# A change to a kernel

A Trainium2 kernel in raw Bass. Each change is traced through the code before it is run; then its result is given, and at the end why.

## The inputs

From the reference program:

~~~python
D_MODEL = 1024
BATCH = 1
SEQ = 128
DEPTH = 2
DEC_BATCH = 1
DEC_SEQ = 256
PAST_LEN = 128
GRID_W = 64
HEAD_DIM = 64
FOURIER_CH = D_MODEL // 4
FOURIER_GROUPS = 4
FOURIER_GW = FOURIER_CH // FOURIER_GROUPS
NA_DIM = D_MODEL - FOURIER_CH
NA_HEADS = NA_DIM // HEAD_DIM
NA_MAX_ROWS = 8
NA_COLS = 16
EVEN_IN = FOURIER_CH + 3 * NA_DIM
POOL_WINDOWS = (2, 4, 8, 16)
POOL_CH = D_MODEL // 4
POOL_GW = POOL_CH // len(POOL_WINDOWS)
RWKV_DIM = D_MODEL - POOL_CH
RWKV_HEADS = RWKV_DIM // HEAD_DIM
DECAY_LORA = 64
ICLR_LORA = 64
GATE_LORA = 128
RWKV_IN = 3 * RWKV_DIM + 2 * DECAY_LORA + 2 * ICLR_LORA + GATE_LORA
ODD_IN = POOL_CH + RWKV_IN
RW_SPLITS = (RWKV_DIM, 2 * RWKV_DIM, 3 * RWKV_DIM, 3 * RWKV_DIM + DECAY_LORA, 3 * RWKV_DIM + 2 * DECAY_LORA,
             3 * RWKV_DIM + 2 * DECAY_LORA + ICLR_LORA, 3 * RWKV_DIM + 2 * DECAY_LORA + 2 * ICLR_LORA)
D_FF = 2816
N_EXPERTS = 8
TOP_K = 2
D_FF_EXPERT = 1408
N_EVEN = (DEPTH + 1) // 2
N_ODD = DEPTH // 2
~~~

The reference program's inputs, by name, type and shape:

~~~text
x_prompt: float32 [1, 128, 1024]
x_sample: float32 [1, 256, 1024]
cache_na_k: float32 [1, 1, 128, 12, 64]
cache_na_v: float32 [1, 1, 128, 12, 64]
state_wkv: float32 [1, 1, 2, 12, 64, 64]
c: float32 [1, 1024]
c_ctx: float32 [1024]
mod_w: float32 [2, 1024, 6144]
mod_b: float32 [2, 6144]
norm_mix: float32 [2, 1024]
norm_ffn: float32 [2, 1024]
norm_final: float32 [1024]
na_w_in: float32 [1, 1024, 2560]
fourier_w: float32 [1, 4, 64, 64]
na_rel_bias: float32 [1, 12, 15, 31]
na_w_out: float32 [1, 1024, 1024]
ffn_w_gate: float32 [1, 1024, 2816]
ffn_w_up: float32 [1, 1024, 2816]
ffn_w_down: float32 [1, 2816, 1024]
rw_w_in: float32 [1, 1024, 2944]
pool_w: float32 [1, 4, 64, 64]
pool_scale: float32 [1, 256]
shift_mu: float32 [1, 2, 2688]
decay_w0: float32 [1, 2, 768]
decay_up: float32 [1, 2, 64, 768]
iclr_a0: float32 [1, 2, 768]
iclr_up: float32 [1, 2, 64, 768]
gate_up: float32 [1, 128, 768]
k_k: float32 [1, 768]
k_a: float32 [1, 768]
r_k: float32 [1, 12, 64]
gn_w: float32 [1, 768]
gn_b: float32 [1, 768]
rw_w_out: float32 [1, 1024, 1024]
router_w: float32 [1, 1024, 8]
router_b: float32 [1, 8]
moe_w_gate: float32 [1, 8, 1024, 1408]
moe_w_up: float32 [1, 8, 1024, 1408]
moe_w_down: float32 [1, 8, 1408, 1024]
~~~

## The kernel

This version passes the check below. Parts that the changes do not touch are left out, as marked.

~~~python
import math
from contextlib import ExitStack
import concourse.bass as bass
from concourse import mybir
F32 = mybir.dt.float32
F32R = mybir.dt.float32r
I32 = mybir.dt.int32
ALU = mybir.AluOpType
ACT = mybir.ActivationFunctionType
AX = mybir.AxisListType
P = 128
D = 1024
KT = D // P
SEQ, DEC = 128, 256
TOK = SEQ + DEC
TT = TOK // P
BANK = 512
HD = 64
PAIRS = 6
GRID_W, ROWS, WIN = 64, 4, 16
BIAS_ROW, BIAS_HEAD = 31, 15 * 31
FF = 2816
FFE = 1408
NE = 8
C = 64
NCH = TOK // C
RMS_EPS, GN_EPS, L2_EPS = 1e-6, 64e-5, 1e-12
DECAY = math.exp(-0.5)
LEVELS = (2, 4, 8, 16, 32)
MAX_ITEMS = 13
ITEM_COLS = 16
POOL_WINDOWS = (2, 4, 8, 16)
CONSTS = {}
# ... lines 34 to 39 left out
N_CONSTS = _at
def steps(names):
    names = list(names)
    place = {name: i for i, name in enumerate(names)}
    assert len(place) == len(names)
    given = []
    def inc(name):
        assert place[name] == len(given) % len(names), name
        given.append(name)
        return 1
    def at(name, j=0):
        return j * len(names) + place[name] + 1
    return inc, at
class Core:
    def __init__(self, nc, I, O):
        self.nc, self.I, self.O = nc, I, O
def build(nc, I, O):
    with ExitStack() as whole:
        R = Core(nc, I, O)
        R.sem = lambda name: whole.enter_context(nc.semaphore(name))
        R.passed = R.sem("wait_passed")
        R.sb = lambda name, shape, dt=F32: whole.enter_context(nc.sbuf_tensor(name, shape, dt))
        R.PS = whole.enter_context(nc.psum_tensor("banks", [P, 8, BANK], F32))
        R.B = [R.PS[:, i, :] for i in range(8)]
        R.X = R.sb("residual", [P, TT, D])
        R.HT = R.sb("normed_by_channel", [P, KT, TOK])
        R.ident = R.sb("identity", [P, P])
        R.spot = R.sb("spot", [P, 8])
        R.scale_col = R.sb("scale_columns", [P, 4, KT, 2])
        R.shift_col = R.sb("shift_columns", [P, 4, KT, 2])
        R.VT = R.sb("parameter_columns", [P, 50])
        R.ffn_gate = R.sb("ffn_gate_rows", [P, 2, D])
        R.cond = R.sb("silu_cond", [P, KT, 32])
        R.bias_rows = nc.dram_tensor("bias_rows", [P, 12 * 2 * ROWS * GRID_W], F32).ap()
        R.bias_spread = R.sem("bias_spread")
        R.x_loaded, R.mod_small = R.sem("x_loaded"), R.sem("mod_small_loaded")
        R.mod_loaded = [R.sem(f"mod_w_loaded{s}") for s in range(10)]
# ... lines 77 to 83 left out
def local(R):
    stack = ExitStack()
    return stack, lambda name, shape, dt=F32: stack.enter_context(R.nc.sbuf_tensor(name, shape, dt))
def tables_for(R, function, place):
    R.nc.scalar.activation(R.spot[:, place:place + 1], R.spot[:, 0:1], function)
def const(R, name):
    a, b = CONSTS[name]
    return R.I["consts"][:, a:b]
# ... lines 92 to 114 left out
            def _(dve):
                nc.vector.memset(R.spot[:, :], 1.0)
                nc.vector.memset(R.cond[:, :, :], 0.0).then_inc(cleared, 1)
            @block.tensor
            def _(pe):
                pe.wait_ge(load_rows, 7 * 16)
                pe.wait_ge(load_const, 16)
                nc.tensor.transpose(R.B[0][:, 0:50], rows[:, :], R.ident[0:50, 0:50]).then_inc(turned, 1)
            @block.scalar
            def _(act):
                act.wait_ge(turned, 1)
                nc.scalar.activation(R.VT[:, :], R.B[0][:, 0:50], ACT.Copy).then_inc(copied, 1)
                act.wait_ge(cleared, 1)
                nc.scalar.activation(R.cond[:, :, 0], R.B[0][:, 0:8], ACT.Silu)
                nc.scalar.activation(R.cond[:, :, 1], R.B[0][:, 8:16], ACT.Silu)
def modulation_buffers(R, sb):
    R.mod_w = sb("mod_w_slots", [P, len(R.mod_loaded), 2048])
    R.mod_bias, R.mod_pick = sb("mod_bias_row", [1, 3, 2048]), sb("pick", [P, 2, P])
def modulation_rows(R, sp):
    sp.dma_start(R.mod_bias[0:1, :, :], R.I["mod_b"][0:1, :].rearrange("a (g n) -> a g n", g=3)).then_inc(R.mod_small, 16)
    sp.dma_start(R.mod_pick[:, :, :], const(R, "pick").rearrange("p (c n) -> p c n", c=2)).then_inc(R.mod_small, 16)
def modulation_loads(R, sp, chunks):
    for u in chunks:
        g, k = divmod(u, KT)
        s = u % len(R.mod_loaded)
        sp.dma_start(R.mod_w[:, s, :], R.I["mod_w"][0, k * P:(k + 1) * P, g * 2048:(g + 1) * 2048]).then_inc(R.mod_loaded[s], 16)
def modulation(R, ahead):
    nc = R.nc
    stack, sb = local(R)
    with stack:
        W = R.mod_w
        bias, pick, small = R.mod_bias, R.mod_pick, R.mod_small
        one = sb("mod_one", [1, 32])
        M = sb("mod_rows", [P, 3, BANK])
# ... lines 149 to 161 left out
            def _(sp):
                for u in range(SLOTS, 3 * KT):
                    sp.wait_ge(used, u - SLOTS + 1)
                    modulation_loads(R, sp, [u])
                ahead(sp)
                sp.wait_ge(R.x_loaded, 32)
# ... lines 168 to 232 left out
def second_modulation(R):
    nc = R.nc
    stack, sb = local(R)
    with stack:
# ... lines 237 to 240 left out
        A = R.mod_sums
# ... lines 242 to 260 left out
            def _(act):
                for i in range(0, 8, 2):
                    _, c, to, h = gates[i]
                    act.wait_ge(pe_done, pe_at(f"gate{i}"))
                    nc.scalar.activation(to[:, c, h * BANK:(h + 1) * BANK], R.B[i][:, :], ACT.Copy)
# ... lines 266 to 279 left out
def normed(R, n, ahead=None):
    nc = R.nc
    stack, sb = local(R)
    with stack:
        XN = sb(f"scaled{n}", [P, TT, D])
# ... lines 285 to 293 left out
                def _(sp):
                    ahead(sp)
# ... lines 296 to 311 left out
            def _(dve):
                dve.wait_ge(act_done, act_at("squares"))
                nc.vector.tensor_scalar(ms[:, :], ss[:, :], 1.0 / D, RMS_EPS, ALU.mult, ALU.add).then_inc(dve_done, dve_inc("mean"))
                dve.wait_ge(act_done, act_at("root"))
                nc.vector.reciprocal(rs[:, :], rt[:, :]).then_inc(dve_done, dve_inc("rstd"))
                dve.wait_ge(dve_done, dve_at("rstd"))
                nc.vector.tensor_scalar(XN[:, 1, :], R.X[:, 1, :], rs[:, 1:2], None, ALU.mult).then_inc(dve_done, dve_inc("scaled1"))
                for k in range(1, KT, 2):
                    dve.wait_ge(turned, k + 1)
                    for c, cols in ((0, slice(0, SEQ)), (1, slice(SEQ, TOK))):
                        nc.vector.tensor_scalar(R.HT[:, k, cols], R.B[k][:, cols], R.scale_col[:, n, k, c:c + 1],
                                                R.shift_col[:, n, k, c:c + 1], ALU.mult, ALU.add)
            @block.tensor
            def _(pe):
                pe.wait_ge(act_done, act_at("scaled2"))
                pe.wait_ge(dve_done, dve_at("scaled1"))
                for k in range(KT):
                    for t in range(TT):
                        mm = nc.tensor.transpose(R.B[k][:, t * P:(t + 1) * P], XN[:, t, k * P:(k + 1) * P], R.ident[:, :])
                    mm.then_inc(turned, 1)
def layer0(R):
    whole, sb = local(R)
# ... lines 334 to 351 left out
                    def first_pair(sp):
                        for m in range(3):
                            qkv_load(R, sp, m, 0)
                        ctx_k_load(R, sp, 0)
                        ctx_v_load(R, sp, 0)
                    fourier(R, ahead=first_pair)
                    attention(R, ahead=lambda sp: mixed_loads(R, sp, R.I["na_w_out"][0]))
                    def first_tiles(sp):
                        for p in range(2):
                            dense_loads(R, sp, p, p * P)
# ... lines 362 to 369 left out
def fourier_buffers(R, sb):
    R.f_w = sb("fourier_w_in", [P, KT, 256])
    R.f_tables = sb("dft_channels", [P, 256]), sb("dft_latent", [P, 4, DEC]), sb("dft_prompt", [P, 2, SEQ])
    R.f_w_in, R.f_tables_in = R.sem("fw_in"), R.sem("fw_tables")
def fourier_loads(R, sp):
    dc, ds, dp = R.f_tables
    sp.dma_start(R.f_w[:, :, :], R.I["na_w_in"][0].rearrange("(k p) n -> p k n", p=P)[:, :, 0:256]).then_inc(R.f_w_in, 16)
    sp.dma_start(dc[:, :], const(R, "dft_c")).then_inc(R.f_tables_in, 16)
    sp.dma_start(ds[:, :, :], const(R, "dft_s").rearrange("p (a n) -> p a n", a=4)).then_inc(R.f_tables_in, 16)
    sp.dma_start(dp[:, :, :], const(R, "dft_p").rearrange("p (a n) -> p a n", a=2)).then_inc(R.f_tables_in, 16)
def fourier(R, ahead):
    nc = R.nc
    stack, sb = local(R)
    with stack:
        W, (dc, ds, dp) = R.f_w, R.f_tables
        GW = sb("group_w", [P, 2, P])
        fT = sb("fourier_in", [P, 2, TOK])
        XCS = sb("channel_dft", [P, TT, 2, 256])
# ... lines 388 to 395 left out
            def _(dve):
                nc.vector.memset(GW[:, :, :], 0.0).then_inc(zero, 1)
            @block.sync
            def _(sp):
                sp.wait_ge(zero, 1)
                for g in range(4):
                    sp.dma_start(GW[64 * (g % 2):64 * (g % 2) + 64, g // 2, 64 * (g % 2):64 * (g % 2) + 64],
                                 R.I["fourier_w"][0, g]).then_inc(gw, 16)
                ahead(sp)
            @block.gpsimd
            def _(pool):
                rows_of = R.bias_rows.rearrange("(a c) (h t r k) -> a t h c r k", a=2, h=12, t=2, r=ROWS)
                for i in range(ROWS):
                    for r in range(ROWS):
                        src = bass.AP(R.I["na_rel_bias"].tensor, (7 - i + r) * BIAS_ROW + 15,
                                      [[BIAS_HEAD, 12], [-1, GRID_W], [1, GRID_W]])
                        pool.dma_start(rows_of[i % 2, i // 2, :, :, r, :], src).then_inc(R.bias_spread, 16)
# ... lines 413 to 456 left out
def attention_buffers(R, sb):
    R.qkv_w, R.ctx_k, R.ctx_v = sb("qkv_w", [P, 3, KT, P]), sb("ck", [P, P]), sb("cv", [P, P])
    R.qkv_in = [R.sem(f"{m}_w_loaded") for m in "qkv"]
    R.ctx_k_in, R.ctx_v_in = R.sem("ctx_k_loaded"), R.sem("ctx_v_loaded")
def qkv_load(R, sp, m, c):
    w_in = R.I["na_w_in"][0].rearrange("(k p) n -> p k n", p=P)
    sp.dma_start(R.qkv_w[:, m, :, :], w_in[:, :, 256 + 768 * m:1024 + 768 * m][:, :, bass.ds(c, P)]).then_inc(R.qkv_in[m], 16)
def ctx_k_load(R, sp, c):
    sp.dma_start(R.ctx_k[:, :], R.I["cache_na_k"][0, 0].rearrange("n h d -> n (h d)")[:, bass.ds(c, P)]).then_inc(R.ctx_k_in, 16)
def ctx_v_load(R, sp, c):
    sp.dma_start(R.ctx_v[:, :], R.I["cache_na_v"][0, 0].rearrange("n h d -> n (h d)")[:, bass.ds(c, P)]).then_inc(R.ctx_v_in, 16)
def attention(R, ahead):
    nc = R.nc
    stack, sb = local(R)
    with stack:
        W, ck, cv = R.qkv_w, R.ctx_k, R.ctx_v
        qT, kT = sb("qT", [P, TOK]), sb("kT", [P, TOK])
        V = sb("v", [P, TT, P])
# ... lines 475 to 477 left out
        S = sb("scores", [P, 2, TOK])
        Pn = sb("probs", [P, 2, TOK])
        PT = sb("probs_T", [P, 2, TOK])
# ... lines 481 to 495 left out
        def bias_loads(sp, j):
            sp.dma_start(bias[:, :, :, :], R.bias_rows.rearrange("p (j n) -> p j n", j=PAIRS)[:, bass.ds(j, 1), :]
                         .rearrange("p a (h t n) -> p (a h) t n", h=2, t=2)).then_inc(b_loaded, 16)
# ... lines 499 to 528 left out
            def _(pool):
                with pool.Fori(0, PAIRS) as j:
                    pool.wait_ge(dve_done, dve_at("kp", j))
                    pool.dma_start(nk[:, bass.ds(j * P, P)], kp[:, :]).then_inc(stored, 16)
                    pool.dma_start(nv[:, bass.ds(j * P, P)], V[:, 0, :]).then_inc(stored, 16)
                pool.wait_ge(stored, 32 * PAIRS)
# ... lines 535 to 557 left out
                    def scores(u):
                        h, t = units[u]
                        rows = slice(64 * h, 64 * h + 64)
                        if u >= 2:
                            pe.wait_ge(dve_done, dve_at(f"s{u - 2}", j))
                        if t == 0:
                            mm = nc.tensor.matmul(R.B[u % 2][:, 0:SEQ], qT[rows, 0:SEQ], kT[rows, 0:SEQ], start=True, stop=True)
                        else:
                            q = qT[rows, t * P:(t + 1) * P]
                            nc.tensor.matmul(R.B[u % 2][:, 0:DEC], q, kT[rows, SEQ:TOK], start=True, stop=True)
                            mm = nc.tensor.matmul(R.B[u % 2][:, DEC:TOK], q, ckT[rows, :], start=True, stop=True)
                        mm.then_inc(pe_done, pe_inc(f"s{u}"))
# ... lines 570 to 649 left out
                    def weighed(u):
                        n = SEQ if units[u][1] == 0 else TOK
                        dve.wait_ge(act_done, act_at(f"exp{u}", j))
                        nc.vector.reciprocal(inv[:, u:u + 1], tot[:, u:u + 1]).then_inc(dve_done, dve_inc(f"inv{u}"))
                        dve.wait_ge(dve_done, dve_at(f"inv{u}", j))
                        nc.vector.tensor_scalar(Pn[:, u % 2, 0:n], Pn[:, u % 2, 0:n], inv[:, u:u + 1], None, ALU.mult).then_inc(dve_done, dve_inc(f"p{u}"))
# ... lines 656 to 660 left out
def mixed_buffers(R, sb, l):
    R.w_out, R.w_out_in = sb(f"w_out{l}", [P, KT, D]), [R.sem(f"w_out{l}_{q}") for q in range(4)]
def mixed_loads(R, sp, w_out):
    for q in range(4):
        sp.dma_start(R.w_out[:, 2 * q:2 * q + 2, :], w_out[2 * q * P:(2 * q + 2) * P, :].rearrange("(k p) n -> p k n", p=P))\
            .then_inc(R.w_out_in[q], 16)
def mixed(R, l, ahead):
    nc = R.nc
    stack, sb = local(R)
    with stack:
        W, loaded = R.w_out, R.w_out_in
        Y = sb(f"gated{l}", [P, 6, BANK])
# ... lines 673 to 675 left out
            def _(sp):
                ahead(sp)
            @block.tensor
            def _(pe):
                for t in range(TT):
                    for h in range(2):
                        for k in range(KT):
                            if t == 0 and h == 0 and k % 2 == 0:
                                pe.wait_ge(loaded[k // 2], 16)
                            mm = nc.tensor.matmul(R.B[2 * t + h][:, :], R.MT[:, k, t * P:(t + 1) * P], W[:, k, h * BANK:(h + 1) * BANK],
                                                  start=(k == 0), stop=(k == KT - 1))
                        mm.then_inc(done, 1)
            @block.scalar
            def _(act):
                tables_for(R, ACT.Sqrt, 1)
            @block.vector
            def _(dve):
                for u in range(6):
                    t, h = divmod(u, 2)
                    dve.wait_ge(done, u + 1)
                    nc.vector.tensor_tensor(Y[:, u, :], R.B[u][:, :], R.mix_gate[:, min(t, 1), h * BANK:(h + 1) * BANK], ALU.mult)\
                        .then_inc(gated, 1)
            @block.gpsimd
            def _(pool):
                for u in range(6):
                    t, h = divmod(u, 2)
                    x = R.X[:, t, h * BANK:(h + 1) * BANK]
                    pool.wait_ge(gated, u + 1)
                    nc.gpsimd.tensor_tensor(x, x, Y[:, u, :], ALU.add)
def dense_buffers(R, sb):
    R.gu_w, R.gu_in = sb("gate_up_w", [P, 2, 2, KT, P]), [R.sem(f"gate_up_loaded{p}") for p in range(2)]
def dense_loads(R, sp, p, c):
    for m, name in enumerate(("ffn_w_gate", "ffn_w_up")):
        w = R.I[name][0].rearrange("(k p) n -> p k n", p=P)
        sp.dma_start(R.gu_w[:, p, m, :, :], w[:, :, bass.ds(c, P)]).then_inc(R.gu_in[p], 16)
def dense_ffn(R):
    nc = R.nc
    stack, sb = local(R)
    NF = FF // P
    with stack:
        W, loaded = R.gu_w, R.gu_in
        G = sb("hidden", [P, NF, TOK])
        sil = sb("silu", [P, 2, TOK])
        ND = 3
        WD = sb("down_w", [P, ND, 2, D])
        Y = sb("ffn_gated", [P, 6, BANK])
        MW = sb("next_mod_w", [P, 3, 2 * D])
# ... lines 723 to 730 left out
            def _(sp):
                with sp.Fori(0, NF // 2 - 1) as i:
                    c = sp.snap(i * (2 * P) + 2 * P)
                    for p in range(2):
                        sp.wait_ge(tile_done, 2 * i + p + 3)
                        dense_loads(R, sp, p, c + p * P)
# ... lines 737 to 782 left out
            def _(act):
                act.sem_inc(gate_free, 2)
                with act.Fori(0, NF // 2) as i:
                    for p in range(2):
                        act.wait_ge(tile_done, 2 * i + p + 3)
                        act.wait_ge(up_free, 2 * i + p + 1)
                        nc.scalar.activation(sil[:, p, :], R.B[2 * p][:, 0:TOK], ACT.Silu).then_inc(gate_free, 1)
# ... lines 790 to 794 left out
                def gated_tiles(i):
                    for p in range(2):
                        dve.wait_ge(gate_free, 2 * i + p + 3)
                        nc.vector.tensor_tensor(G[:, :, :].rearrange("p f n -> p (f n)")[:, bass.ds(i * (2 * TOK) + p * TOK, TOK)],
                                                sil[:, p, :], R.B[2 * p + 1][:, 0:TOK], ALU.mult).then_inc(up_free, 1)
# ... lines 800 to 822 left out
        R.MT = sb("mixed_by_channel1", [P, KT, TOK])
# ... lines 824 to 834 left out
PARAMS = ("w0_f", "w0_b", "a0_f", "a0_b", "k_k", "k_a", "r_k", "gn_w", "gn_b", "prev_r", "prev_k", "prev_v",
          "next_r", "next_k", "next_v", "self_r", "self_k", "self_v", "half_w0_f", "half_w0_b", "half_a0_f", "half_a0_b",
          "one_less_k_a")
N_PARAMS = len(PARAMS)
PAD = 16
PADDED = PAD + SEQ + PAD + DEC + PAD
LINE = TOK + 3
STREAMS = ((0, SEQ, 0), (SEQ, TOK, 1))
def pool_lora(R, ahead):
    nc = R.nc
    stack, sb = local(R)
    with stack:
        W = sb("pool_lora_w", [P, KT, 640])
# ... lines 848 to 850 left out
        GW = sb("pool_w_pairs", [P, 2, P])
# ... lines 852 to 868 left out
                def put(a):
                    nonlocal q
                    n = a.shape[0] // P
                    sp.dma_start(rows[q:q + n, :], a.rearrange("(r p) -> r p", p=P)).then_inc(r_in, 16)
                    q += n
# ... lines 874 to 976 left out
CHAINS = [(1, 0, [2, 3, 4, 5], 3), (1, 1, [5, 4, 3, 2], 3), (0, 0, [0, 1], 0), (0, 1, [1, 0], 0)]
SLOTS = 8
CHAIN_STEPS = [(s, n) for s in range(4) for n, ch in enumerate(CHAINS) if s < len(ch[2])]
def before_slot(d, chunk):
    return next(first + chunks.index(chunk) for _, dr, chunks, first in CHAINS if dr == d and chunk in chunks)
def scan_buffers(R, sb):
    R.rkv_w, R.lora_up, R.state_in = sb("rkv_w", [P, 3, KT, P]), sb("lora_up", [P, 3, P]), sb("state_in", [HD, 2, 2, HD])
    R.scan_masks, R.same_head, R.chunk_starts = sb("scan_masks", [P, 2, 8, P]), sb("same_head", [P, P]), sb("chunk_starts", [P, TOK])
    R.rk_w_in, R.v_w_in, R.lora_up_in, R.state_in_loaded, R.scan_consts_in = (
        R.sem(n) for n in ("rk_w_in", "v_w_in", "lora_up_in", "state_in_loaded", "scan_consts_in"))
def rkv_loads(R, q, c, ms):
    w_dram = R.I["rw_w_in"][0].rearrange("(k p) n -> p k n", p=P)
    for m in ms:
        q.dma_start(R.rkv_w[:, m, :, :], w_dram[:, :, 256 + 768 * m:1024 + 768 * m][:, :, bass.ds(c, P)]).then_inc(R.rk_w_in if m < 2 else R.v_w_in, 16)
def pair_loads(R, q, c, h):
    ups = [R.I[n][0].rearrange("d l n -> (d l) n") for n in ("decay_up", "iclr_up")] + [R.I["gate_up"][0]]
    for m in range(3):
        q.dma_start(R.lora_up[:, m, :], ups[m][:, bass.ds(c, P)]).then_inc(R.lora_up_in, 16)
    st_in = R.I["state_wkv"][0, 0].rearrange("d h v k -> v d h k")
    for d in range(2):
        q.dma_start(R.state_in[:, d, :, :], st_in[:, d, bass.ds(h, 2), :]).then_inc(R.state_in_loaded, 16)
def scan_loads(R, sp):
    rkv_loads(R, sp, 0, range(3))
    pair_loads(R, sp, 0, 0)
    sp.dma_start(R.scan_masks[:, :, :, :], const(R, "masks").rearrange("p (d i n) -> p d i n", d=2, i=8)).then_inc(R.scan_consts_in, 16)
    sp.dma_start(R.same_head[:, :], const(R, "halves")).then_inc(R.scan_consts_in, 16)
    sp.dma_start(R.chunk_starts[:, :], const(R, "chunk")).then_inc(R.scan_consts_in, 16)
def rwkv(R):
    nc = R.nc
    stack, sb = local(R)
    with stack:
        W, up, s0, masks, halves, chunk = R.rkv_w, R.lora_up, R.state_in, R.scan_masks, R.same_head, R.chunk_starts
# ... lines 1009 to 1015 left out
        ET = sb("chunk_decay", [P, 2, NCH])
# ... lines 1017 to 1021 left out
        TM = sb("token_major", [P, TT, 7, P])
        LB = TM[:, 0, 0:3, :].rearrange("p q n -> p (q n)")
        AT, Q1, BT, Q2, T, TI, XM = (sb(n, [P, TT, 4, P]) for n in ("A_T", "Q1_T", "B_T", "Q2_T", "inv", "inv_T", "masked"))
        BV = km[:, :, :].rearrange("p a n -> p (a n)").rearrange("p (t q n) -> p t q n", t=TT, q=4)
        U = nka[:, :, :].rearrange("p a n -> p (a n)").rearrange("p (t d h n) -> p t d h n", t=TT, d=2, h=2)
        NN = T[:, :, :, :].rearrange("p t q n -> p (t q n)")[:, 0:TT * 4 * HD].rearrange("p (t q n) -> p t q n", t=TT, q=4)
        MX = E3[:, :, :].rearrange("p a n -> p (a n)").rearrange("p (t d n) -> p t d n", t=TT, d=2)
        ST = sb("states", [P, 2, SLOTS, HD])
        OS, so = E4[:, 0, :], sb("state_out", [HD, 2, P])
        rk, bonus, y = D0, D1, mid
        B = R.B
        w_in, wv_in, up_in, s_in, c_in, stored = R.rk_w_in, R.v_w_in, R.lora_up_in, R.state_in_loaded, R.scan_consts_in, R.sem("state_stored")
        NL = len(LEVELS)
# ... lines 1035 to 1037 left out
        RAW_BANK = (6, 7, 0)
# ... lines 1039 to 1067 left out
        of = lambda name, par=par: par[:, PARAMS.index(name):PARAMS.index(name) + 1]
# ... lines 1069 to 1107 left out
                def project(m, ks=range(KT)):
                    for k in ks:
                        mm = nc.tensor.matmul(B[RAW_BANK[m]][:, 0:TOK], W[:, m, k, :], R.HT[:, k, :], start=(k == 0), stop=(k == KT - 1))
                    if k == KT - 1:
                        mm.then_inc(projected, proj_inc("rkv"[m]))
# ... lines 1113 to 1271 left out
                def copy_raw(m, j):
                    act.wait_ge(projected, proj_at("rkv"[m], j))
                    for a0, b0, s in STREAMS:
                        i = nc.scalar.activation(raw[:, m, 1 + a0 + s:1 + b0 + s], B[RAW_BANK[m]][:, a0:b0], ACT.Copy)
                    i.then_inc(raw_ready, raw_inc("rkv"[m]))
# ... lines 1277 to 1492 left out
                    turn(j, True)
                turn(PAIRS - 1, False)
def moe(R):
    stack, sb = local(R)
    with stack:
        R.H = sb("normed_by_token", [P, TT, D])
        R.place = sb("place_in_item", [P, TT, ITEM_COLS])
        R.weight = sb("weight_in_item", [P, TT, ITEM_COLS])
        R.slots = sb("slot_numbers", [P, P])
        R.items = sb("item_experts", [1, ITEM_COLS + 1], I32)
        router_buffers(R, sb)
        expert_buffers(R, sb)
        def first_loads(sp):
            router_loads(R, sp)
            first_expert(R, sp)
        normed(R, 3, ahead=first_loads)
        routed(R)
        experts(R)
def router_buffers(R, sb):
    R.router = sb("router_cols", [P, KT, NE]), sb("router_bias", [1, NE])
    R.router_consts = sb("before_token", [P, P]), sb("all_ones", [P, P]), sb("item_numbers", [P, ITEM_COLS]), sb("lower_first", [P, NE])
    R.router_in = R.sem("router_loaded")
def router_loads(R, sp):
    RW, rb = R.router
    before, ones, item, lower = R.router_consts
    sp.dma_start(RW[:, :, :], R.I["router_w"][0].rearrange("(k p) e -> p k e", p=P)).then_inc(R.router_in, 16)
    sp.dma_start(rb[:, :], R.I["router_b"]).then_inc(R.router_in, 16)
    for buf, name in ((before, "before"), (ones, "ones"), (R.slots, "slot"), (item, "item"), (lower, "lower8")):
        sp.dma_start(buf[:, :], const(R, name)).then_inc(R.router_in, 16)
def routed(R):
    nc = R.nc
    stack, sb = local(R)
    with stack:
        (RW, rb), (before, ones, item, lower), one = R.router, R.router_consts, sb("router_one", [1, P])
        lg, eq, o1, o2, mk, cb, rank = (sb(f"route_{n}", [P, TT, NE]) for n in ("logits", "equal", "first", "second", "mask", "combine", "rank"))
        m1, m2, rm, df, g1, g2 = (sb(f"route_{n}", [P, TT]) for n in ("max1", "max2", "pick", "diff", "gate1", "gate2"))
        cnt, nb, big, end, start = (sb(f"expert_{n}", [P, NE]) for n in ("count", "blocks", "third", "end", "start"))
        own, low, prod = (sb(f"item_{n}", [P, ITEM_COLS, NE]) for n in ("owner", "low", "product"))
        base, ex, itf = sb("item_base", [P, ITEM_COLS]), sb("item_expert", [P, ITEM_COLS]), sb("item_row", [1, ITEM_COLS + 1])
        loaded = R.router_in
        turned, t_out = R.sem("h_turned"), R.sem("h_copied")
        pe_done = R.sem("route_pe_done")
        pe_inc, pe_at = steps(["logits", "rank"])
        act_done = R.sem("route_act_done")
        act_inc, act_at = steps(["exp"])
        dve_done = R.sem("route_dve_done")
        dve_inc, dve_at = steps(["one", "lg", "m1", "eq1", "pr1", "rm1", "o1", "lg2", "m2", "eq2", "pr2", "rm2", "o2", "df",
                                         "den", "g1", "g2", "mask", "c1", "c2", "cb", "cnt", "nb1", "nb2", "nb", "end", "start",
                                         "low", "own0", "own", "ps", "bs", "b1", "base", "pe", "ex", "ex1", "row", "items", "rk1", "rk2"]
                        + [x for t in range(TT) for x in (f"pp{t}", f"pl{t}", f"place{t}", f"pw{t}", f"w{t}")])
        with nc.Block() as block:
            @block.tensor
            def _(pe):
                pe.wait_ge(loaded, 7 * 16)
                pe.wait_ge(dve_done, dve_at("one"))
                for t in range(TT):
                    for k in range(KT):
                        nc.tensor.matmul(R.B[0][:, t * NE:(t + 1) * NE], R.HT[:, k, t * P:(t + 1) * P], RW[:, k, :], start=(k == 0), stop=False)
                    mm = nc.tensor.matmul(R.B[0][:, t * NE:(t + 1) * NE], one[0:1, :], rb[0:1, :], start=False, stop=True)
                mm.then_inc(pe_done, pe_inc("logits"))
                for t in range(TT):
                    for h in range(2):
                        for k in range(4):
                            mm = nc.tensor.transpose(R.B[2 + 2 * t + h][:, k * P:(k + 1) * P], R.HT[:, 4 * h + k, t * P:(t + 1) * P], R.ident[:, :])
                        mm.then_inc(turned, 1)
                pe.wait_ge(dve_done, dve_at("mask"))
                for t in range(TT):
                    for s in range(t):
                        nc.tensor.matmul(R.B[1][:, t * NE:(t + 1) * NE], ones[:, :], mk[:, s, :], start=(s == 0), stop=False)
                    nc.tensor.matmul(R.B[1][:, t * NE:(t + 1) * NE], before[:, :], mk[:, t, :], start=(t == 0), stop=True)
                for s in range(TT):
                    mm = nc.tensor.matmul(R.B[1][:, TT * NE:(TT + 1) * NE], ones[:, :], mk[:, s, :], start=(s == 0), stop=(s == TT - 1))
                mm.then_inc(pe_done, pe_inc("rank"))
            @block.scalar
            def _(act):
                for u in range(2 * TT):
                    act.wait_ge(turned, u + 1)
                    nc.scalar.activation(R.H[:, u // 2, (u % 2) * BANK:(u % 2 + 1) * BANK], R.B[2 + u][:, :], ACT.Copy)
                act.wait_ge(dve_done, dve_at("df"))
                nc.scalar.activation(g2[:, :], df[:, :], ACT.Exp).then_inc(act_done, act_inc("exp"))
            @block.vector
            def _(dve):
                v = nc.vector
                wide = lambda x: x.unsqueeze(2).broadcast_to([P, TT, NE])
                per_e = lambda x: x.unsqueeze(1).broadcast_to([P, ITEM_COLS, NE])
                per_i = lambda x: x.unsqueeze(2).broadcast_to([P, ITEM_COLS, NE])
                v.memset(one[:, :], 1.0).then_inc(dve_done, dve_inc("one"))
                dve.wait_ge(loaded, 7 * 16)
                dve.wait_ge(pe_done, pe_at("logits"))
                v.tensor_copy(lg[:, :, :], R.B[0][:, 0:TT * NE].rearrange("p (t e) -> p t e", t=TT)).then_inc(dve_done, dve_inc("lg"))
                dve.wait_ge(dve_done, dve_at("lg"))
                for n, (m, o) in enumerate(((m1, o1), (m2, o2)), 1):
                    v.tensor_reduce(m[:, :], lg[:, :, :], AX.X, ALU.max).then_inc(dve_done, dve_inc(f"m{n}"))
                    dve.wait_ge(dve_done, dve_at(f"m{n}"))
                    v.tensor_tensor(eq[:, :, :], lg[:, :, :], wide(m[:, :]), ALU.is_equal).then_inc(dve_done, dve_inc(f"eq{n}"))
                    dve.wait_ge(dve_done, dve_at(f"eq{n}"))
                    v.tensor_tensor(eq[:, :, :], eq[:, :, :], lower[:, :].unsqueeze(1).broadcast_to([P, TT, NE]), ALU.mult).then_inc(dve_done, dve_inc(f"pr{n}"))
                    dve.wait_ge(dve_done, dve_at(f"pr{n}"))
                    v.tensor_reduce(rm[:, :], eq[:, :, :], AX.X, ALU.max).then_inc(dve_done, dve_inc(f"rm{n}"))
                    dve.wait_ge(dve_done, dve_at(f"rm{n}"))
                    v.tensor_tensor(o[:, :, :], eq[:, :, :], wide(rm[:, :]), ALU.is_equal).then_inc(dve_done, dve_inc(f"o{n}"))
                    dve.wait_ge(dve_done, dve_at(f"o{n}"))
                    if n == 1:
                        v.scalar_tensor_tensor(out=lg[:, :, :], in0=o1[:, :, :], scalar=-1e30, in1=lg[:, :, :], op0=ALU.mult, op1=ALU.add).then_inc(dve_done, dve_inc("lg2"))
                        dve.wait_ge(dve_done, dve_at("lg2"))
                v.tensor_tensor(df[:, :], m2[:, :], m1[:, :], ALU.subtract).then_inc(dve_done, dve_inc("df"))
                dve.wait_ge(act_done, act_at("exp"))
                v.tensor_scalar(g1[:, :], g2[:, :], 1.0, None, ALU.add).then_inc(dve_done, dve_inc("den"))
                dve.wait_ge(dve_done, dve_at("den"))
                v.reciprocal(g1[:, :], g1[:, :]).then_inc(dve_done, dve_inc("g1"))
                dve.wait_ge(dve_done, dve_at("g1"))
                v.tensor_tensor(g2[:, :], g2[:, :], g1[:, :], ALU.mult).then_inc(dve_done, dve_inc("g2"))
                dve.wait_ge(dve_done, dve_at("g2"))
                v.tensor_tensor(mk[:, :, :], o1[:, :, :], o2[:, :, :], ALU.add).then_inc(dve_done, dve_inc("mask"))
                dve.wait_ge(dve_done, dve_at("mask"))
                v.tensor_tensor(o1[:, :, :], o1[:, :, :], wide(g1[:, :]), ALU.mult).then_inc(dve_done, dve_inc("c1"))
                v.tensor_tensor(o2[:, :, :], o2[:, :, :], wide(g2[:, :]), ALU.mult).then_inc(dve_done, dve_inc("c2"))
                dve.wait_ge(dve_done, dve_at("c2"))
                v.tensor_tensor(cb[:, :, :], o1[:, :, :], o2[:, :, :], ALU.add).then_inc(dve_done, dve_inc("cb"))
                dve.wait_ge(dve_done, dve_at("cb"))
                dve.wait_ge(pe_done, pe_at("rank"))
                v.tensor_copy(rank[:, :, :], R.B[1][:, 0:TT * NE].rearrange("p (t e) -> p t e", t=TT))
                v.tensor_copy(cnt[:, :], R.B[1][:, TT * NE:(TT + 1) * NE]).then_inc(dve_done, dve_inc("cnt"))
                dve.wait_ge(dve_done, dve_at("cnt"))
                v.tensor_scalar(nb[:, :], cnt[:, :], float(P), 1.0, ALU.is_gt, ALU.add).then_inc(dve_done, dve_inc("nb1"))
                v.tensor_scalar(big[:, :], cnt[:, :], float(2 * P), None, ALU.is_gt).then_inc(dve_done, dve_inc("nb2"))
                dve.wait_ge(dve_done, dve_at("nb2"))
                v.tensor_tensor(nb[:, :], nb[:, :], big[:, :], ALU.add).then_inc(dve_done, dve_inc("nb"))
                dve.wait_ge(dve_done, dve_at("nb"))
                v.tensor_tensor_scan(end[:, :], ones[:, 0:NE], nb[:, :], 0.0, ALU.mult, ALU.add).then_inc(dve_done, dve_inc("end"))
                dve.wait_ge(dve_done, dve_at("end"))
                v.tensor_tensor(start[:, :], end[:, :], nb[:, :], ALU.subtract).then_inc(dve_done, dve_inc("start"))
                dve.wait_ge(dve_done, dve_at("start"))
                v.tensor_tensor(low[:, :, :], per_i(item[:, :]), per_e(start[:, :]), ALU.is_ge).then_inc(dve_done, dve_inc("low"))
                v.tensor_tensor(own[:, :, :], per_i(item[:, :]), per_e(end[:, :]), ALU.is_lt).then_inc(dve_done, dve_inc("own0"))
                dve.wait_ge(dve_done, dve_at("own0"))
                v.tensor_tensor(own[:, :, :], own[:, :, :], low[:, :, :], ALU.mult).then_inc(dve_done, dve_inc("own"))
                dve.wait_ge(dve_done, dve_at("own"))
                v.tensor_tensor(prod[:, :, :], own[:, :, :], per_e(start[:, :]), ALU.mult).then_inc(dve_done, dve_inc("ps"))
                dve.wait_ge(dve_done, dve_at("ps"))
                v.tensor_reduce(base[:, :], prod[:, :, :], AX.X, ALU.add).then_inc(dve_done, dve_inc("bs"))
                dve.wait_ge(dve_done, dve_at("bs"))
                v.tensor_tensor(base[:, :], item[:, :], base[:, :], ALU.subtract).then_inc(dve_done, dve_inc("b1"))
                dve.wait_ge(dve_done, dve_at("b1"))
                v.tensor_scalar(base[:, :], base[:, :], float(P), None, ALU.mult).then_inc(dve_done, dve_inc("base"))
                dve.wait_ge(dve_done, dve_at("base"))
                v.tensor_tensor(prod[:, :, :], own[:, :, :], per_e(lower[:, :]), ALU.mult).then_inc(dve_done, dve_inc("pe"))
                dve.wait_ge(dve_done, dve_at("pe"))
                v.tensor_reduce(ex[:, :], prod[:, :, :], AX.X, ALU.add).then_inc(dve_done, dve_inc("ex"))
                dve.wait_ge(dve_done, dve_at("ex"))
                v.tensor_copy(itf[0:1, ITEM_COLS:ITEM_COLS + 1], end[0:1, NE - 1:NE])
                v.tensor_scalar(ex[0:1, :], ex[0:1, :], 1.0, None, ALU.max).then_inc(dve_done, dve_inc("ex1"))
                dve.wait_ge(dve_done, dve_at("ex1"))
                v.tensor_scalar(itf[0:1, 0:ITEM_COLS], ex[0:1, :], -1.0, float(NE), ALU.mult, ALU.add).then_inc(dve_done, dve_inc("row"))
                dve.wait_ge(dve_done, dve_at("row"))
                v.tensor_copy(R.items[:, :], itf[:, :]).then_inc(dve_done, dve_inc("items"))
                v.scalar_tensor_tensor(out=rank[:, :, :], in0=rank[:, :, :], scalar=1e4, in1=mk[:, :, :], op0=ALU.add, op1=ALU.mult).then_inc(dve_done, dve_inc("rk1"))
                dve.wait_ge(dve_done, dve_at("rk1"))
                v.tensor_scalar(rank[:, :, :], rank[:, :, :], -1e4, None, ALU.add).then_inc(dve_done, dve_inc("rk2"))
                dve.wait_ge(dve_done, dve_at("rk2"))
                for t in range(TT):
                    v.tensor_tensor(prod[:, :, :], own[:, :, :], per_e(rank[:, t, :]), ALU.mult).then_inc(dve_done, dve_inc(f"pp{t}"))
                    dve.wait_ge(dve_done, dve_at(f"pp{t}"))
                    v.tensor_reduce(R.place[:, t, :], prod[:, :, :], AX.X, ALU.add).then_inc(dve_done, dve_inc(f"pl{t}"))
                    dve.wait_ge(dve_done, dve_at(f"pl{t}"))
                    v.tensor_tensor(R.place[:, t, :], R.place[:, t, :], base[:, :], ALU.subtract).then_inc(dve_done, dve_inc(f"place{t}"))
                    v.tensor_tensor(prod[:, :, :], own[:, :, :], per_e(cb[:, t, :]), ALU.mult).then_inc(dve_done, dve_inc(f"pw{t}"))
                    dve.wait_ge(dve_done, dve_at(f"pw{t}"))
                    v.tensor_reduce(R.weight[:, t, :], prod[:, :, :], AX.X, ALU.add).then_inc(dve_done, dve_inc(f"w{t}"))
                    dve.wait_ge(dve_done, dve_at(f"w{t}"))
RAW, SPLIT, DOWN_RAW, DOWN_SPLIT = 4, 4, 8, 3
GU_CHUNKS, DOWN_CHUNKS = 2 * KT, FFE // P
EARLY = 2
def expert_buffers(R, sb):
    R.e_w, R.e_down = sb("expert_gate_up", [P, RAW, FFE]), sb("expert_down", [P, DOWN_RAW, D])
    R.e_w_in, R.e_down_in = [R.sem(f"gate_up_in{s}") for s in range(RAW)], [R.sem(f"down_in{s}") for s in range(DOWN_RAW)]
def gate_up_load(R, q, e, u):
    k, m = divmod(u, 2)
    w = R.I[("moe_w_gate", "moe_w_up")[m]]
    q.dma_start(R.e_w[:, u % RAW, :], w[0, bass.ds(e, 1), k * P:(k + 1) * P, :].rearrange("a p n -> (a p) n")).then_inc(R.e_w_in[u % RAW], 16)
def down_load(R, q, e, f):
    q.dma_start(R.e_down[:, f % DOWN_RAW, :], R.I["moe_w_down"][0, bass.ds(e, 1), f * P:(f + 1) * P, :].rearrange("a p n -> (a p) n"))\
        .then_inc(R.e_down_in[f % DOWN_RAW], 16)
def first_expert(R, sp):
    for u in range(RAW):
        gate_up_load(R, sp, 0, u)
def experts(R):
    nc = R.nc
    stack, sb = local(R)
    with stack:
        raw, raw_down, w_in, d_in = R.e_w, R.e_down, R.e_w_in, R.e_down_in
        WH, WL = sb("gate_up_high", [P, SPLIT, FFE], F32R), sb("gate_up_low", [P, SPLIT, FFE], F32R)
        DH, DL = sb("down_high", [P, DOWN_SPLIT, D], F32R), sb("down_low", [P, DOWN_SPLIT, D], F32R)
        hgH, hgL = sb("gathered_high", [P, KT, P], F32R), sb("gathered_low", [P, KT, P], F32R)
        gu = sb("expert_hidden", [P, FFE])
        guTH, guTL = sb("hidden_T_high", [P, DOWN_CHUNKS, P], F32R), sb("hidden_T_low", [P, DOWN_CHUNKS, P], F32R)
        Y = sb("expert_out", [P, D])
        G, GW, GT = (sb(n, [P, TT, P]) for n in ("one_hot", "one_hot_weighted", "scatter"))
        acc = R.HT[:, :, :].rearrange("p k n -> p (k n)").rearrange("p (t d) -> p t d", t=TT)
        B = R.B
        high, low, d_high, d_low = (R.sem(n) for n in ("gate_up_high_ready", "gate_up_low_ready", "down_high_ready", "down_low_ready"))
        w_used, d_used = R.sem("gate_up_multiplied"), R.sem("down_multiplied")
        down_uses = [len(range(s, DOWN_CHUNKS, DOWN_RAW)) for s in range(DOWN_RAW)]
        CH = ((0, 512), (512, 1024), (1024, FFE))
        pe_done = R.sem("exp_pe_done")
        pe_inc, pe_at = steps(["t0", "t1", "t2", "tw"] + [f"sc{u}" for u in range(6)])
        act_done = R.sem("exp_act_done")
        act_inc, act_at = steps(["silu", "t0", "t1", "t2", "y"])
        dve_done = R.sem("exp_dve_done")
        dve_inc, dve_at = steps(["GW", "gu", "tw", "t0", "t1", "t2", "y"])
        one_hot, gathered = R.sem("one_hot_ready"), R.sem("tokens_gathered")
        g_high, g_low = ([R.sem(f"gathered_{n}{h}") for h in range(2)] for n in ("high", "low"))
        gather_inc, gather_at = steps(["first half", "second half"])
        added = R.sem("scatter_added")
        zero = R.sem("acc_cleared")
        n_items = lambda e: e.value_load(R.items[0:1, ITEM_COLS:ITEM_COLS + 1], min_val=NE, max_val=MAX_ITEMS)
        expert_of = lambda q, i: q.value_load(R.items[0:1, bass.ds(i, 1)], min_val=0, max_val=NE - 1)
        all_multiplied = lambda i: GU_CHUNKS * i + (GU_CHUNKS + SPLIT)
        down_finished = lambda i: DOWN_CHUNKS * i + (DOWN_CHUNKS + 1)
        with nc.Block() as block:
            @block.sync
            def _(sp):
                n = n_items(sp)
                with sp.Fori(0, n) as i:
                    e, following = expert_of(sp, i), expert_of(sp, i + 1)
                    for u in range(RAW, GU_CHUNKS + RAW):
                        sp.wait_ge(low, GU_CHUNKS * i + (u - RAW + 1))
                        sp.sem_inc(R.passed, 1)
                        gate_up_load(R, sp, e if u < GU_CHUNKS else following, u % GU_CHUNKS)
                for s in range(RAW):
                    sp.wait_ge(w_in[s], n * (16 * GU_CHUNKS // RAW) + 16)
                    sp.sem_inc(R.passed, 1)
            @block.gpsimd
            def _(pool):
                n = n_items(pool)
                for f in range(DOWN_CHUNKS):
                    if f >= DOWN_RAW:
                        pool.wait_ge(d_low, f - DOWN_RAW + 1)
                    down_load(R, pool, 0, f)
                with pool.Fori(1, n) as i:
                    e = expert_of(pool, i)
                    for f in range(DOWN_CHUNKS):
                        pool.wait_ge(d_low, DOWN_CHUNKS * i + max(f - DOWN_RAW + 1, 0))
                        pool.sem_inc(R.passed, 1)
                        down_load(R, pool, e, f)
            @block.tensor
            def _(pe):
                pe.sem_inc(w_used, SPLIT)
                pe.sem_inc(d_used, 1)
                def gather(i):
                    pe.wait_ge(one_hot, i + 1)
                    for k in range(KT):
                        for t in range(TT):
                            mm = nc.tensor.matmul(B[6 + k // 4][:, (k % 4) * P:(k % 4 + 1) * P], R.H[:, t, k * P:(k + 1) * P], G[:, t, :],
                                                  start=(t == 0), stop=(t == TT - 1))
                        if k % 4 == 3:
                            mm.then_inc(gathered, gather_inc(("first half", "second half")[k // 4]))
                def split_product(out, a, b, first, last):
                    nc.tensor.matmul(out, a[0], b[0], start=first, stop=False)
                    nc.tensor.matmul(out, a[0], b[1], start=False, stop=False)
                    return nc.tensor.matmul(out, a[1], b[0], start=False, stop=last)
                n = n_items(pe)
                gather(0)
                with pe.Fori(0, n) as i:
                    for u in range(GU_CHUNKS):
                        k, m = divmod(u, 2)
                        s = u % SPLIT
                        pe.wait_ge(low, GU_CHUNKS * i + (u + 1))
                        if u % KT == 0:
                            pe.wait_ge(g_low[u // KT], i + 1)
                        for c, (a, b) in enumerate(CH):
                            if k == 0:
                                pe.wait_ge(added, 6 * i + (3 * m + c + 1))
                            mm = split_product(B[3 * m + c][:, 0:b - a], (hgH[:, k, :], hgL[:, k, :]), (WH[:, s, a:b], WL[:, s, a:b]),
                                               k == 0, k == KT - 1)
                        mm.then_inc(w_used, 1)
                    gather(i + 1)
                    pe.wait_ge(dve_done, dve_at("gu", i))
                    for c in range(3):
                        fs = range(4 * c, min(4 * c + 4, DOWN_CHUNKS))
                        for f in fs:
                            mm = nc.tensor.transpose(B[c][:, (f % 4) * P:(f % 4 + 1) * P], gu[:, f * P:(f + 1) * P], R.ident[:, :])
                        mm.then_inc(pe_done, pe_inc(f"t{c}"))
                    pe.wait_ge(g_low[1], i + 2)
                    for t in range(TT):
                        mm = nc.tensor.transpose(B[7][:, t * P:(t + 1) * P], GW[:, t, :], R.ident[:, :])
                    mm.then_inc(pe_done, pe_inc("tw"))
                    pe.wait_ge(g_low[0], i + 2)
                    pe.wait_ge(dve_done, dve_at("tw", i))
                    for f in range(DOWN_CHUNKS):
                        pe.wait_ge(d_low, DOWN_CHUNKS * i + (f + 1))
                        if f % 4 == 0:
                            pe.wait_ge(dve_done, dve_at(f"t{f // 4}", i))
                        s = f % DOWN_SPLIT
                        for h in range(2):
                            cols = slice(h * BANK, (h + 1) * BANK)
                            mm = split_product(B[6 + h][:, :], (guTH[:, f, :], guTL[:, f, :]), (DH[:, s, cols], DL[:, s, cols]),
                                               f == 0, f == DOWN_CHUNKS - 1)
                        mm.then_inc(d_used, 1)
                    pe.wait_ge(act_done, act_at("y", i))
                    pe.wait_ge(dve_done, dve_at("y", i))
                    pe.sem_inc(R.passed, 1)
                    for u in range(6):
                        t, h = divmod(u, 2)
                        nc.tensor.matmul(B[u][:, :], GT[:, t, :], Y[:, h * BANK:(h + 1) * BANK], start=True, stop=True).then_inc(pe_done, pe_inc(f"sc{u}"))
            @block.scalar
            def _(act):
                n = n_items(act)
                def keep_gathered(i):
                    for h in range(2):
                        act.wait_ge(gathered, gather_at(("first half", "second half")[h], i))
                        nc.scalar.activation(hgH[:, 4 * h:4 * h + 4, :], B[6 + h][:, :].rearrange("p (k n) -> p k n", k=4), ACT.Copy).then_inc(g_high[h], 1)
                def split_down(f, i):
                    act.wait_ge(d_used, DOWN_CHUNKS * i + (max(f - DOWN_SPLIT + 1, 0) + 1))
                    act.wait_ge(d_in[f % DOWN_RAW], 16 * down_uses[f % DOWN_RAW] * i + 16 * (f // DOWN_RAW + 1))
                    nc.scalar.activation(DH[:, f % DOWN_SPLIT, :], raw_down[:, f % DOWN_RAW, :], ACT.Copy).then_inc(d_high, 1)
                def split_gate_up(u, i):
                    act.wait_ge(w_used, GU_CHUNKS * i + (u + 1))
                    act.wait_ge(w_in[u % RAW], (16 * GU_CHUNKS // RAW) * i + 16 * (u // RAW + 1))
                    nc.scalar.activation(WH[:, u % SPLIT, :], raw[:, u % RAW, :], ACT.Copy).then_inc(high, 1)
                keep_gathered(0)
                for u in range(EARLY):
                    split_gate_up(u, 0)
                with act.Fori(0, n) as i:
                    for u in range(EARLY, GU_CHUNKS):
                        split_gate_up(u, i)
                    for f in range(DOWN_SPLIT):
                        split_down(f, i)
                    act.wait_ge(w_used, all_multiplied(i) - 1)
                    for c, (a, b) in enumerate(CH):
                        ins = nc.scalar.activation(gu[:, a:b], B[c][:, 0:b - a], ACT.Silu)
                    ins.then_inc(act_done, act_inc("silu"))
                    keep_gathered(i + 1)
                    for c in range(3):
                        fs = slice(4 * c, min(4 * c + 4, DOWN_CHUNKS))
                        w = (fs.stop - fs.start) * P
                        act.wait_ge(pe_done, pe_at(f"t{c}", i))
                        nc.scalar.activation(guTH[:, fs, :], B[c][:, 0:w].rearrange("p (k n) -> p k n", n=P), ACT.Copy).then_inc(act_done, act_inc(f"t{c}"))
                    for f in range(DOWN_SPLIT, DOWN_CHUNKS):
                        split_down(f, i)
                    for u in range(EARLY):
# ... lines 1834 to 1837 left out
            def _(dve):
# ... lines 1839 to 1841 left out
                def mark(i):
                    for t in range(TT):
                        ins = v.tensor_scalar(G[:, t, :], R.slots[:, :], R.place[:, t, bass.ds(i, 1)], None, ALU.is_equal)
                    ins.then_inc(one_hot, 1)
                def keep_gathered(i):
                    for h in range(2):
                        ks = slice(4 * h, 4 * h + 4)
                        dve.wait_ge(g_high[h], i + 1)
                        v.tensor_tensor(hgL[:, ks, :], B[6 + h][:, :].rearrange("p (k n) -> p k n", k=4), hgH[:, ks, :], ALU.subtract).then_inc(g_low[h], 1)
                def split_down(f, i):
                    dve.wait_ge(d_high, DOWN_CHUNKS * i + (f + 1))
                    s = f % DOWN_SPLIT
                    v.tensor_tensor(DL[:, s, :], raw_down[:, f % DOWN_RAW, :], DH[:, s, :], ALU.subtract).then_inc(d_low, 1)
                def split_gate_up(u, i):
                    dve.wait_ge(high, GU_CHUNKS * i + (u + 1))
                    v.tensor_tensor(WL[:, u % SPLIT, :], raw[:, u % RAW, :], WH[:, u % SPLIT, :], ALU.subtract).then_inc(low, 1)
                mark(0)
                v.memset(acc, 0.0).then_inc(zero, 1)
# ... lines 1860 to 1863 left out
                with dve.Fori(0, n) as i:
# ... lines 1865 to 1869 left out
                    for u in range(EARLY, GU_CHUNKS):
                        split_gate_up(u, i)
                    for f in range(DOWN_SPLIT):
                        split_down(f, i)
                    dve.wait_ge(w_used, all_multiplied(i))
# ... lines 1875 to 1881 left out
                    for c in range(3):
# ... lines 1883 to 1885 left out
                        v.tensor_tensor(guTL[:, fs, :], B[c][:, 0:w].rearrange("p (k n) -> p k n", n=P), guTH[:, fs, :], ALU.subtract)\
                            .then_inc(dve_done, dve_inc(f"t{c}"))
                    for f in range(DOWN_SPLIT, DOWN_CHUNKS):
                        split_down(f, i)
                    split_gate_up(GU_CHUNKS, i)
# ... lines 1891 to 1900 left out
def finish(R):
    nc = R.nc
    stack, sb = local(R)
    with stack:
        XN = sb("final", [P, TT, D])
# ... lines 1906 to 1915 left out
            def _(sp):
                sp.dma_start(wrow[:, :], R.I["norm_final"].partition_broadcast(P)).then_inc(w_loaded, 16)
                ys = R.O["y_sample"][0].rearrange("(t p) d -> p t d", p=P)
                for t in range(TT):
                    sp.wait_ge(dve_done, dve_at(f"y{t}"))
                    sp.dma_start(R.O["y_prompt"][0] if t == 0 else ys[:, t - 1, :], XN[:, t, :]).then_inc(stored, 16)
                sp.wait_ge(stored, 16 * TT)
            @block.scalar
            def _(act):
                tables_for(R, ACT.Sqrt, 5)
                for t in range(TT):
                    act.wait_ge(dve_done, dve_at(f"x{t}"))
                    nc.scalar.activation(XN[:, t, :], R.X[:, t, :], ACT.Square, accum_out=ss[:, t:t + 1]).then_inc(act_done, act_inc(f"square{t}"))
                act.wait_ge(dve_done, dve_at("mean"))
                nc.scalar.activation(rt[:, :], ms[:, :], ACT.Sqrt).then_inc(act_done, act_inc("root"))
# ... lines 1931 to 1947 left out
    def put(name, x):
        lo, hi = CONSTS[name]
        a[:, lo:hi] = np.asarray(x, np.float32).reshape(P, hi - lo)
# ... lines 1951 to 1953 left out
    same = (p // 64 == f // 64)
# ... lines 1955 to 1990 left out
_OUTS = [("y_prompt", (1, SEQ, D)), ("y_sample", (1, DEC, D)), ("new_k", (1, 1, SEQ, 12, HD)),
         ("new_v", (1, 1, SEQ, 12, HD)), ("new_state", (1, 1, 2, 12, HD, HD))]
def kernel(**inputs):
    import numpy as np
    from concourse import bacc
    from concourse.bass_utils import run_bass_kernel_spmd
    nc = bacc.Bacc("TRN2", target_bir_lowering=False, num_devices=1)
    arrays = {f"in_{n}": np.ascontiguousarray(a) for n, a in inputs.items()}
    arrays["in_consts"] = constants(np)
    I = {n[3:]: nc.dram_tensor(n, a.shape, mybir.dt.from_np(a.dtype), kind="ExternalInput").ap() for n, a in arrays.items()}
    O = {n: nc.dram_tensor(f"out_{n}", s, F32, kind="ExternalOutput").ap() for n, s in _OUTS}
    build(nc, I, O)
    r = run_bass_kernel_spmd(nc, [arrays], core_ids=[0])
    return tuple(r.results[0][f"out_{n}"] for n, _ in _OUTS)
~~~

## The check

Each version is built for the chip and then run in the instruction-level simulator with its race detector on. The run must end, and the outputs must be finite and agree with the reference within bounds. A version can fail by a data race, a semaphore race, a deadlock, NaN or inf, wrong values, a read of memory that it has not written, or a refusal by the build. The simulator fills memory that was never written with NaN and refuses most reads of bytes that still belong to an earlier tile.

## Change 1, to the kernel above

~~~diff
--- before.py
+++ after.py
@@ -1660,7 +1660,7 @@
                     dve.wait_ge(dve_done, dve_at(f"pw{t}"))
                     v.tensor_reduce(R.weight[:, t, :], prod[:, :, :], AX.X, ALU.add).then_inc(dve_done, dve_inc(f"w{t}"))
                     dve.wait_ge(dve_done, dve_at(f"w{t}"))
-RAW, SPLIT, DOWN_RAW, DOWN_SPLIT = 4, 4, 8, 3
+RAW, SPLIT, DOWN_RAW, DOWN_SPLIT = 5, 4, 6, 3
 GU_CHUNKS, DOWN_CHUNKS = 2 * KT, FFE // P
 EARLY = 2
 def expert_buffers(R, sb):
~~~

### Trace

1. The diff has one hunk, the line `RAW, SPLIT, DOWN_RAW, DOWN_SPLIT = 5, 4, 6, 3`. RAW goes from 4 to 5: `R.e_w` becomes [P, 5, 1408], `R.e_w_in` has five semaphores, and `u % RAW`, `u // RAW`, `16 * GU_CHUNKS // RAW`, `first_expert` and the sync loop all follow it. DOWN_RAW goes from 8 to 6: `R.e_down` becomes [P, 6, 1024], `R.e_down_in` has six semaphores, and the pool waits, `down_uses` and `split_down` follow it. SPLIT and DOWN_SPLIT stay.

2. Space per partition: one more gate/up slot adds 1408·4 = 5632 bytes, and two fewer down slots remove 2·4096 = 8192. The total shrinks by 2560 bytes, so space is no obstacle.

3. Down ring: do six slots hold for 11 chunks? On the first item, f=6 writes slot 0 after `d_low` ≥ 1, and f=10 writes slot 4 after `d_low` ≥ 5; each waits for the chunk that held its slot. On item 1, f=0 to 5 wait for 11, which is all of item 0, f=6 waits for 12, and f=10 for 16.

4. Down counts: `down_uses` is [2,2,2,2,2,1]. For slot 0 at i=1 and f=6, ACT waits for 32 + 32 = 64, and four loads have been counted there. For slot 5 at i=1 and f=5, it waits for 16 + 16 = 32, after two loads. The next load into a slot always follows the DVE subtraction of the old one, which follows ACT's wait, so this half is consistent.

5. Gate/up ring, item 0: `first_expert` loads chunks 0 to 4 into slots 0 to 4. Sync's u=5 waits for `low` ≥ 1 and loads slot 0, u=10 waits for 6 and loads slot 0, and u=15 waits for 11 and loads chunk 15 into slot 0, last held by chunk 10. These are ordered.

6. Does the wrap to the next expert keep the rotation? `gate_up_load(R, sp, ..., u % GU_CHUNKS)` takes the slot from the wrapped number. At u=16 it receives chunk 0 and writes slot 0, after `sp.wait_ge(low, GU_CHUNKS * i + (u - RAW + 1))`, which is 12. That proves chunk 11, held in slot 1, was consumed. Slot 0, however, was given chunk 15 by the immediately preceding load. With four slots 16 % 4 is 0, so the numbers agreed; 16 % 5 is 1.

7. Does anything else order the two loads of slot 0? Chunk 15's load was issued after `low` ≥ 11; chunk 0's next load is issued after `low` ≥ 12. No wait on `w_in[0]` stands between them on sync. The Trainium skill's DMA page states that DMAs through the same queue are not ordered in their writes and that the completion semaphore is the ordering available. Thus two DMA writes to `R.e_w[:, 0, :]` are unordered. ACT's copy and the DVE's subtraction of chunk 15 also read that slot, and `low` = 12 covers neither, since chunk 15 is number 16.

8. The other wrapped loads: u=17 writes slot 1 after 13, with chunk 11 done; u=20 writes slot 4 after 16, with chunk 14 done. Only slot 0 collides.

9. Semaphore of slot 0: ACT's wait for chunk 15 is `w_in[0]` ≥ 64. Chunks 0, 5 and 10 give 48, and the last 16 can be mixed from chunk 15 and the next chunk 0, whose engines finish independently. This semaphore ambiguity comes from the same overlap.

10. Later counts: `16 * GU_CHUNKS // RAW` is 51. At i=1, u=2 waits for `w_in[2]` ≥ 67, while chunks 2, 7, 12 and the next 2 give 64. The next increment there is chunk 7, which waits for `low` ≥ 19, the subtraction of that chunk 2. This stops the kernel if item 1 is reached, and n is at least 8. The DVE's `split_gate_up(GU_CHUNKS, i)` also reads slot 1 where chunk 0 sits in slot 0. ACT's early calls on lines 1834 to 1837 are left out.

11. Ranking: the overlapping slot-0 writes come in item 0, on every trip through u=15 and u=16, before the item-1 wait for 67 can stall. The ambiguous wait of 64 comes with them, after the second write is issued. The forecast is a data race on slot 0 of `expert_gate_up`, with a semaphore race and a hang as the next candidates.

Verdict before the run: it fails with a data race (chance of passing: 2 in 100).

### Result

The version failed with a data race.

~~~text
RaceCondition: Single-core race (core 0)
WRITE(expert_gate_up) without proper synchronization with prior op WRITE(expert_gate_up) that updates gate_up_in0 to 64, but this WRITE only waited on gate_up_in0 >= 48. Both are SDMA packets (numbered per (queue, engine) ring, over the whole run, in the order their producers registered them): prior is packets on HWDGE queue of SP (qSPDynamicHW) engines 0,1,2,3,4,5,6,7,8,9,10,11,12,13,14,15 (#224 on engine 0); current is packets on HWDGE queue of SP (qSPDynamicHW) engines 0,1,2,3,4,5,6,7,8,9,10,11,12,13,14,15 (#225 on engine 0): same ring (engine 0), but no packet from #224 up to (not includin [cut]
Prior Instruction I-5387 :  SP DMACopy out=[dt.float32@expert_gate_up_set:[[7040, 128], [1, 1408]], R64[SP_bcreg0_lo:SP_bcreg0_hi]] in=[dt.float32@in_moe_w_up_set:R[SP_tmp_5380][[1408, 128], [1, 1408]], R64[SP_bcreg0_lo:SP_bcreg0_hi]] queue=qSPDynamicHW mode=Copy oob_is_err=True cce_op=AluOpType.bypass single_packet=False ant_dge_precooked=True  update:S[gate_up_in0]+=16
Current Instruction I-5396 :  SP DMACopy out=[dt.float32@expert_gate_up_set:[[7040, 128], [1, 1408]], R64[SP_bcreg0_lo:SP_bcreg0_hi]] in=[dt.float32@in_moe_w_gate_set:R[SP_tmp_5394][[1408, 128], [1, 1408]], R64[SP_bcreg0_lo:SP_bcreg0_hi]] queue=qSPDynamicHW mode=Copy oob_is_err=True cce_op=AluOpType.bypass single_packet=False ant_dge_precooked=True  update:S[gate_up_in0]+=16
~~~

## Trying a fix

Steps 6 and 7 found it: prior #224 is chunk 15 in slot 0, current #225 the next chunk 0, with 48 proven of `gate_up_in0`, not 64. The message is cut. Repair: load after chunk 15's subtraction, with step 10's readers and counts following `u % GU_CHUNKS % RAW`.

~~~diff
--- before.py
+++ after.py
@@ -1694,4 +1694,5 @@
         w_used, d_used = R.sem("gate_up_multiplied"), R.sem("down_multiplied")
         down_uses = [len(range(s, DOWN_CHUNKS, DOWN_RAW)) for s in range(DOWN_RAW)]
+        gu_uses = [len(range(s, GU_CHUNKS, RAW)) for s in range(RAW)]
         CH = ((0, 512), (512, 1024), (1024, FFE))
         pe_done = R.sem("exp_pe_done")
@@ -1717,9 +1718,9 @@
                     e, following = expert_of(sp, i), expert_of(sp, i + 1)
                     for u in range(RAW, GU_CHUNKS + RAW):
-                        sp.wait_ge(low, GU_CHUNKS * i + (u - RAW + 1))
+                        sp.wait_ge(low, GU_CHUNKS * i + (u - RAW + 1 if u < GU_CHUNKS else GU_CHUNKS))
                         sp.sem_inc(R.passed, 1)
                         gate_up_load(R, sp, e if u < GU_CHUNKS else following, u % GU_CHUNKS)
                 for s in range(RAW):
-                    sp.wait_ge(w_in[s], n * (16 * GU_CHUNKS // RAW) + 16)
+                    sp.wait_ge(w_in[s], n * (16 * gu_uses[s]) + 16)
                     sp.sem_inc(R.passed, 1)
             @block.gpsimd
@@ -1809,6 +1810,8 @@
                 def split_gate_up(u, i):
                     act.wait_ge(w_used, GU_CHUNKS * i + (u + 1))
-                    act.wait_ge(w_in[u % RAW], (16 * GU_CHUNKS // RAW) * i + 16 * (u // RAW + 1))
-                    nc.scalar.activation(WH[:, u % SPLIT, :], raw[:, u % RAW, :], ACT.Copy).then_inc(high, 1)
+                    later, v = divmod(u, GU_CHUNKS)
+                    s = v % RAW
+                    act.wait_ge(w_in[s], 16 * gu_uses[s] * i + 16 * (gu_uses[s] * later + v // RAW + 1))
+                    nc.scalar.activation(WH[:, u % SPLIT, :], raw[:, s, :], ACT.Copy).then_inc(high, 1)
                 keep_gathered(0)
                 for u in range(EARLY):
@@ -1855,5 +1858,5 @@
                 def split_gate_up(u, i):
                     dve.wait_ge(high, GU_CHUNKS * i + (u + 1))
-                    v.tensor_tensor(WL[:, u % SPLIT, :], raw[:, u % RAW, :], WH[:, u % SPLIT, :], ALU.subtract).then_inc(low, 1)
+                    v.tensor_tensor(WL[:, u % SPLIT, :], raw[:, u % GU_CHUNKS % RAW, :], WH[:, u % SPLIT, :], ALU.subtract).then_inc(low, 1)
                 mark(0)
                 v.memset(acc, 0.0).then_inc(zero, 1)
~~~

Each wrapped load now waits for all 16 subtractions of its item, so slot 0 is free and its count of 64 is unmixed. Uses per item are 4, 3, 3, 3, 3; the final waits add one load per slot. Chunk 15's subtraction needs no wrapped load, so no cycle appears. Both rings stay at 5 and 6 slots. The remaining risk is the left-out early calls, which likely go through `split_gate_up` with numbers 16 and 17. Chance of passing: 88 in 100.

The patched version passed the check.

The run confirms the patched rings of 5 and 6 slots in the simulator; the patched version was not run on a chip. The left-out early calls were a guess, which the pass fits. The patch cures the fault. It gives up some overlap: chunks 1 to 4 of the following expert need `low` ≥ 12 to 15 but now stand behind chunk 0's wait for 16. Loading them before chunk 0 would keep that overlap. No hunk was tested alone.

## Why change 1 failed

The rule that decides the case comes from the message and from the Trainium skill's DMA page: one ring does not order two DMAs' writes, so the later load needs a wait that covers the earlier one's completion.

Before the change 16 % 4 = 0 gave that wait: u=16 wrote slot 0 after `low` ≥ 13, when chunk 12, its last holder, had been subtracted. On a chip, too, the next expert's chunk 0 could overwrite chunk 15 before it is read.

The trace in hindsight. Steps 6 and 7 decided it.

The failing run settles only the write-write race. The mixed count of 64 in step 9, and the stall and the mismatched slot read in step 10, were never reached by it. The patched version removes them: slot 0 counts 4 loads per item and the others 3, so the wait for chunk 2 at i=1 is 48 + 16 = 64, and chunk 16 is read from slot 0. The final waits used the same 51 per item and needed the same correction.

The six-slot down ring of steps 3 and 4 was not settled by the failing run, which stopped first; the patched version keeps it and passed.

Step 10 left ACT's early calls open, as their lines are left out.

To carry over. When a ring's slot count changes and the slot comes from an index wrapped by the number of chunks, check whether the count divides that number. If it does not, a wait written for the unwrapped index and the wrapped load name different slots. Such a count can still be used, as the patch shows, when the wait covers the last use of the slot that is really written, and the readers and the semaphore counts follow the same slot.
